# A change to a kernel

A Trainium2 kernel in raw Bass. Each change is traced through the code before it is run; then its result is given, and at the end why.

## The inputs

From the reference program:

~~~python
D_MODEL = 1024
BATCH = 1
SEQ = 256
DEPTH = 2
N_HEADS = 16
HEAD_DIM = D_MODEL // N_HEADS
D_FF = ((8 * D_MODEL // 3 + 127) // 128) * 128
CONV_WIDTH = 3
Q_BLOCK = 128
N_MIXERS = 2
N_MOD = 6
RMS_EPS = 1e-6
N_SB_LAYERS = (DEPTH + 1) // 2
N_FOX_LAYERS = DEPTH // 2
GRID_W = 64
CTX_LEN = 256
N_MIXERS_2 = 4
NORM_EPS = 1e-6
ROPE_THETA = 10000.0
HEAD_DIM_2 = 64
BLOCK = 128
NEG_INF = -1e30
DIFF_HEADS = D_MODEL // (2 * HEAD_DIM_2)
DIFF_V_DIM = 2 * HEAD_DIM_2
DIFF_QK_WIDTH = 2 * DIFF_HEADS * HEAD_DIM_2
DIFF_V_WIDTH = DIFF_HEADS * DIFF_V_DIM
SHORT_CONV_W = 3
WIN_Q_HEADS = D_MODEL // HEAD_DIM_2
WIN_KV_HEADS = 4
WIN_GROUP = WIN_Q_HEADS // WIN_KV_HEADS
WINDOW = 128
SPAN = BLOCK + 2 * WINDOW
CONF_CONV_W = 31
D_FF_2 = -(-(8 * D_MODEL) // (3 * 256)) * 256
_drawn_inputs = setup_inputs
def setup_inputs(seed=0):
    out = dict(first_inputs(seed))
    for name, value in second_inputs(seed + 1).items():
        if name != "x":
            out[name + "_2"] = value
    return out
def setup_inputs(seed=0):
    import zlib
    import numpy as np
    out = dict(_drawn_inputs(seed))
    spreads = {}
    factors = {'g_ffn_post': 2.685,
     'b_conv': 6.979,
     'norm2_2': 3.083,
     'diff_q_norm_2': 8.0,
     'diff_k_norm_2': 8.0,
     'diff_lam_q1_2': 64.0,
     'diff_lam_k1_2': 64.0,
     'diff_lam_q2_2': 8.0,
     'diff_lam_k2_2': 8.0,
     'diff_subln_2': 5.291}
    for name, (base, spread) in spreads.items():
        noise = np.random.default_rng([zlib.crc32(name.encode()), seed]).standard_normal(out[name].shape)
        drawn = base * np.exp(spread * noise) if base else spread * noise
        out[name] = jnp.asarray(drawn.astype(out[name].dtype))
    for name, factor in factors.items():
        out[name] = (out[name] * factor).astype(out[name].dtype)
    return out
~~~

## The kernel

This version passes the check below. Parts that the changes do not touch are left out, as marked.

~~~python
import numpy as np
from contextlib import ExitStack
import concourse.bass as bass
from concourse import mybir
D, S, FF, H, P = 1024, 256, 2816, 16, 128
KT, FT = D // P, FF // P
EPS = 1e-6
NRAW, NSPL = 4, 6
LAYERS = 4
LAM_INIT = 0.8 - 0.6 * float(np.exp(-0.3 * 0))
NEG = -1e30
SM = {}
def _layout():
    at = 0
    for name, n in [("c", 8), ("c2", 8), ("cc", 8)] + [(f"g{l}{k}", 8) for l in range(4) for k in "af"] + \
            [(f"b{l}{p}", 8) for l in range(4) for p in (0, 1, 3, 4)] + \
            [(f"wc{l}{k}", FT) for l in range(2) for k in range(3)] + [(f"bc{l}", FT) for l in range(2)] + \
            [(f"sc{k}", 8) for k in range(3)] + [("bf", 1)]:
        SM[name] = (at, n)
        at += n
    return at
NSM = _layout()
class Queue:
    def __init__(self, eng, sem):
        self.eng, self.sem, self.n, self.seen = eng, sem, 0, {}
    def wait(self, *tokens):
        for sem, value in tokens:
            if self.seen.get(sem.name, 0) < value:
                self.eng.wait_ge(sem, value)
                self.seen[sem.name] = value
    def do(self, f, *tokens):
        self.wait(*tokens)
        self.n += 1
        f(self.eng).then_inc(self.sem, 1)
        return self.sem, self.n
    def quiet(self, f, *tokens):
        self.wait(*tokens)
        f(self.eng)
    def dma(self, f, sem, value, *tokens):
        self.wait(*tokens)
        f(self.eng).then_inc(sem, 16)
        return sem, value
class Slots:
    def __init__(self, items):
        self.items, self.at, self.readers = items, 0, [()] * len(items)
    def take(self):
        i = self.at % len(self.items)
        self.at += 1
        readers, self.readers[i] = self.readers[i], None
        assert readers is not None, "a buffer is taken before it is free"
        return i, self.items[i], readers
    def free(self, i, *tokens):
        self.readers[i] = tokens
def build(nc, A, out):
    f32, f32r = mybir.dt.float32, mybir.dt.float32r
    ALU, ACT, AX = mybir.AluOpType, mybir.ActivationFunctionType, mybir.AxisListType
    stack = ExitStack()
    with stack:
        def sb(name, shape, dt=f32):
            return stack.enter_context(nc.sbuf_tensor(name, shape, dt))
        with nc.sbuf_tensor("att", [P, 10240], f32) as att, nc.sbuf_tensor("oHL", [P, 2, KT, S], f32r) as oHL:
# ... lines 62 to 71 left out
        xn = sb("xn", [P, 2, D])
        tmpt = sb("tmp", [P, 7, 512])
        sm = sb("sm", [P, NSM])
        modc = sb("modc", [P, 6, 8])
# ... lines 76 to 86 left out
        mat = stack.enter_context(nc.psum_tensor("mat", [P, 8, 512], f32))
        sem = lambda n: stack.enter_context(nc.semaphore(n))
        PE, AC, DV, PO, SP = (Queue(e, sem(n)) for e, n in (
            (nc.tensor, "s_pe"), (nc.scalar, "s_act"), (nc.vector, "s_dve"), (nc.gpsimd, "s_pool"), (nc.sync, "s_sp")))
# ... lines 91 to 93 left out
        aH, aL = aHL[:, 0], aHL[:, 1]
        hH, hL = hHL[:, 0], hHL[:, 1]
        oH, oL = oHL[:, 0], oHL[:, 1]
        bank_readers = [() for _ in range(8)]
        tmp = Slots([tmpt[:, i, :] for i in range(7)])
        last_att = [()]
        last_o = [()]
        last_a = [()]
        def bank(b):
            return mat[:, b, :]
        class Banks:
            def __init__(self, ids):
                self.ids, self.at = ids, 0
            def take(self):
                b = self.ids[self.at % len(self.ids)]
                self.at += 1
                return b
        ring = Banks([4, 5, 7])
        mring = Banks([6])
        def load(dst, src, i):
            return SP.dma(lambda e: e.dma_start(dst, src), s_in[i], 16)
# ... lines 115 to 126 left out
        def strict_mask(l_tokens):
            return PO.do(lambda e: e.affine_select(out=msk[:, :], in_=ones[:, :], compare_op=ALU.is_gt, fill=0.0,
                                                   base=0, pattern=[[1, P]], channel_multiplier=-1), *l_tokens)
        t_c = AC.do(lambda e: e.activation(ccol[:, :, :], sm[:, 0:24].rearrange("p (a b) -> p a b", a=3), ACT.Silu), t_sm)
        nraw = [0]
        raw_free = [()] * NRAW
        def fetch(src):
            i = nraw[0] % NRAW
            v = 16 * (nraw[0] // NRAW + 1)
            nraw[0] += 1
            free, raw_free[i] = raw_free[i], None
            assert free is not None, "a slot of the ring is filled before it is free"
            dst = raw[:, i, 0:src.shape[-1]]
            return i, SP.dma(lambda e: e.dma_start(dst, src), s_raw[i], v, *free)
        wseq = []
        for l in range(LAYERS):
            if l < 2:
                wseq += [("wfg", 0)] if l == 1 else []
                wseq += [("qkv%d" % l, 8 + i) for i in range(4)]
                for j in range(4):
                    wseq += [("qkv%d" % l, j), ("qkv%d" % l, 4 + j)]
            elif l == 2:
                wseq += [("qkv2", i) for i in (8, 9, 10, 11, 4, 5, 6, 7, 0, 1, 2, 3)]
# ... lines 150 to 161 left out
        def split_half():
            if nsplit[0] == len(hseq):
                return
            s = nsplit[0] % NSPL
            name, c, half = hseq[nsplit[0]]
            if half == 0:
                part[0] = fetch(A[name][c])
            i, t = part[0]
            nsplit[0] += 1
            if name == "wfg" and half:
                ready.append((s, *ready[-1][1:]))
                return
            src = raw[:, i, 1024 * half:1024 * half + 1024]
            free, split_free[s] = split_free[s], None
            assert free is not None, "a slot is split into before TensorE has done with it"
            hi = AC.do(lambda e: e.activation(whi[:, s, :], src, ACT.Copy), t, *free)
            lo = DV.do(lambda e: e.tensor_tensor(out=wlo[:, s, :], in0=src, in1=whi[:, s, :].bitcast(f32),
                                                 op=ALU.subtract), t, hi, *free)
            if half or name == "wfg":
                raw_free[i] = (lo,)
            ready.append((s, hi, lo, name))
        nused = [0]
        def half_chunk(name):
            s, hi, lo, got = ready[nused[0]]
            assert got == name, (got, name)
            nused[0] += 1
            PE.wait(hi, lo)
            return s, whi[:, s, :], wlo[:, s, :]
        def used(s, token):
            split_free[s] = (token,)
# ... lines 192 to 198 left out
        def mod_step():
# ... lines 200 to 205 left out
            i, t = fetch(A["mod%d" % l][4 * p + q])
            accs = [(0, 0 if l < 2 else 1)] + ([(1, 2)] if l == 2 and p < 2 else [])
            last = None
            for a, c in accs:
                for j in range(2):
# ... lines 211 to 213 left out
                    if kt == 0:
                        last = DV.do(lambda e, src=src, cs=cs, a=a: e.tensor_scalar(acc[:, a, :], src, cs, None, ALU.mult),
                                     t, t_c, *acc_free[a])
                    else:
                        last = DV.do(lambda e, src=src, cs=cs, a=a: e.scalar_tensor_tensor(
                            out=acc[:, a, :], in0=src, scalar=cs, in1=acc[:, a, :], op0=ALU.mult, op1=ALU.add),
                            t, acct[a])
                    acct[a] = last
            raw_free[i] = (last,)
            if q == 3:
                if p in (2, 5):
# ... lines 225 to 230 left out
        def columns(l, p, a, t_acc):
            b = mring.take()
            PE.wait(t_acc, m1, *bank_readers[b])
            for k in range(8):
                f = lambda e, k=k: e.matmul(bank(b)[:, k:k + 1], acc[:, a, k * P:k * P + P], ones[:, 0:1],
                                            start=True, stop=True)
                t = PE.do(f) if k == 7 else PE.quiet(f)
            acc_free[a] = (t,)
            row = (4 if a else 0 if p < 3 else 2) + (p in (1, 4))
# ... lines 240 to 249 left out
        def gate_rows(l, p, t_acc, gi, gtok):
            g = int(p == 5)
            for half in range(2):
                b = mring.take()
                c = slice(512 * half, 512 * half + 512)
                t = PE.do(lambda e: e.matmul(bank(b), ones[:, :], acc[:, 0, c], start=True, stop=True),
                          t_acc, m1, *bank_readers[b])
                t1 = DV.do(lambda e: e.tensor_tensor(out=gtb[:, g, c], in0=bank(b), in1=raw[:, gi, c], op=ALU.add),
                           t, gtok, *gfree[g])
                bank_readers[b] = (t1,)
                if l < 2:
                    c2 = slice(1024 + 512 * half, 1536 + 512 * half)
                    t1 = DV.do(lambda e: e.tensor_tensor(out=gtb[:, g, c], in0=gtb[:, g, c], in1=raw[:, gi, c2],
                                                         op=ALU.mult), t1, gtok)
# ... lines 264 to 267 left out
        def mods(rate, upto):
            mod_debt[0] += rate
            while mod_debt[0] >= 1.0:
                mod_debt[0] -= 1.0
                if nmod[0] < len(modq) and modq[nmod[0]][:2] <= upto:
                    mod_step()
                elif pending:
                    pending.pop(0)()
        def mods_through(l, p):
            while nmod[0] < len(modq) and modq[nmod[0]][:2] <= (l, p):
                mod_step()
            while pending:
                pending.pop(0)()
        stn = [0]
        def cols(n):
            if stn[0] + n > 64:
                stn[0] = 0
            stn[0] += n
            return st[:, stn[0] - n:stn[0]]
        def rstd(ss, n, width, t):
            a = PO.do(lambda e: e.tensor_scalar(ss, ss, 1.0 / n, EPS, ALU.mult, ALU.add), t)
            return PO.do(lambda e: e.tensor_tensor(out=ss, in0=ss, in1=phalf[:, 0:width], op=ALU.pow), a, m2)
        xn_free = [(), ()]
        def norm_rows(src, tsrc):
            tx = []
            for t in range(2):
                ss = cols(1)
                a = AC.do(lambda e: e.activation(xn[:, t, :], src[:, t, :], ACT.Square, accum_out=ss), tsrc[t], *xn_free[t])
                r = rstd(ss, D, 1, a)
                tx.append(DV.do(lambda e: e.tensor_scalar(xn[:, t, :], src[:, t, :], ss, None, ALU.mult), r))
            return tx
        def norm_T(tx, row, dstH, dstL, tmod, wr):
            last = []
            for k2_ in range(4):
                b = ring.take()
                PE.wait(tx[0], t_const, *bank_readers[b])
                for t in range(2):
                    for j in range(2):
                        PE.wait(tx[t])
                        f = lambda e: e.transpose(bank(b)[:, 256 * j + P * t:256 * j + P * t + P],
                                                  xn[:, t, (2 * k2_ + j) * P:(2 * k2_ + j + 1) * P], ident[:, :])
                        if j == t == 1:
                            pt = PE.do(f)
                        else:
                            PE.quiet(f)
                i, tm, fr = tmp.take()
                for j in range(2):
                    kt = 2 * k2_ + j
                    o = tm[:, 256 * j:256 * j + 256]
                    g, h = modc[:, row + 1, kt:kt + 1], modc[:, row, kt:kt + 1]
                    if k2_ % 2:
                        e1 = AC.do(lambda e: e.activation(o, bank(b)[:, 256 * j:256 * j + 256], ACT.Identity,
                                                          bias=h, scale=g), pt, *fr, *tmod)
                    else:
                        e1 = DV.do(lambda e: e.tensor_scalar(o, bank(b)[:, 256 * j:256 * j + 256], g, h,
                                                             ALU.mult, ALU.add), pt, *fr, *tmod)
                bank_readers[b] = (e1,)
                cfree.append(e1)
                last += [split_T(tm.rearrange("p (a b) -> p a b", a=2), e1, dstH[:, 2 * k2_:2 * k2_ + 2, :],
                                 dstL[:, 2 * k2_:2 * k2_ + 2, :], wr)] * 2
                tmp.free(i, *last[-1])
            xn_free[0] = xn_free[1] = (pt,)
            return last
        def split_T(src, t, dh, dl, wr):
            a = AC.do(lambda e: e.activation(dh, src, ACT.Copy), t, *wr)
            b = DV.do(lambda e: e.tensor_tensor(out=dl, in0=src, in1=dh.bitcast(f32), op=ALU.subtract), a, *wr)
            return a, b
        def featmajor(name, th, sH, sL, tiles=2):
            b = bring.take()
            for i in range(tiles):
                s, wh, wl = half_chunk(name)
                wh = wh.rearrange("p (k n) -> p k n", k=8)
                wl = wl.rearrange("p (k n) -> p k n", k=8)
                if i == 0:
                    PE.wait(*bank_readers[b])
                o = bank(b)[:, 256 * i:256 * i + 256]
                for k in range(KT):
                    PE.wait(*th[k])
                    for n, (w, h) in enumerate(((wh, sH), (wh, sL), (wl, sH))):
                        f = lambda e: e.matmul(o, w[:, k, :], h[:, k, :], start=(k == 0 and n == 0),
                                               stop=(k == KT - 1 and n == 2))
                        if k == KT - 1 and n == 2:
                            t = PE.do(f)
                        else:
                            PE.quiet(f)
                used(s, t)
            return b, t
        bring = Banks([4, 7])
        def tokmajor(name, th, sH, sL, nk, first):
            last = first == nk // 2 - 1
            hs = []
            toks = [None, None]
            for j in range(2):
                s, wh, wl = half_chunk(name)
                hs.append((s, wh, wl))
                k = 2 * first + j
                if last and j == 0:
                    continue
                for t in range(2):
                    if first == 0 and j == 0:
                        PE.wait(*bank_readers[2 * t], *bank_readers[2 * t + 1])
                    for jj in (range(2) if last else (j,)):
                        k = 2 * first + jj
                        PE.wait(*th[k])
                        _, wh, wl = hs[jj]
                        for n, (h, w, half) in enumerate([(sH, wh, 0), (sH, wh, 1), (sH, wl, 0), (sH, wl, 1),
                                                          (sL, wh, 0), (sL, wh, 1)]):
                            f = lambda e: e.matmul(
                                mat[:, 2 * t + half, :], h[:, k, P * t:P * t + P], w[:, 512 * half:512 * half + 512],
                                start=(k == 0 and n < 2), stop=(k == nk - 1 and n >= 4))
                            if n == 5 and (jj == 1 or not last):
                                toks[t] = PE.do(f)
                            else:
                                PE.quiet(f)
                if not last:
                    used(s, toks[1])
            if last:
                for s, _, _ in hs:
                    used(s, toks[1])
            return toks
        def post(l, g, t_mm, tgt):
            tx = []
            for t in range(2):
                flat = mat[:, 2 * t:2 * t + 2, :]
                xv = xn[:, t, :].rearrange("p (a b) -> p a b", a=2)
                gv = gtb[:, g, :].rearrange("p (a b) -> p a b", a=2)
                if l < 2:
                    ss = cols(1)
                    a = AC.do(lambda e: e.activation(xv, flat, ACT.Square, accum_out=ss), t_mm[t], *xn_free[t])
                    r = rstd(ss, D, 1, a)
                    b = DV.do(lambda e: e.scalar_tensor_tensor(out=xv, in0=flat, scalar=ss, in1=gv, op0=ALU.mult,
                                                               op1=ALU.mult), r, *tgt)
                else:
                    b = DV.do(lambda e: e.tensor_tensor(out=xv, in0=flat, in1=gv, op=ALU.mult), t_mm[t], *tgt, *xn_free[t])
                c = DV.do(lambda e: e.tensor_tensor(out=x[:, t, :], in0=x[:, t, :], in1=xn[:, t, :], op=ALU.add), b)
                bank_readers[2 * t] = bank_readers[2 * t + 1] = (b,)
                xn_free[t] = (c,)
                tx.append(c)
            gfree[g] = (b,)
            return tx
        tx0 = SP.dma(lambda e: e.dma_start(x[:, :, :], A["x"].rearrange("o (t p) d -> p (o t) d", p=P)), s_in[1], 16)
        tx = [tx0, tx0]
        qT = att[:, 0:2048].rearrange("p (k t) -> p k t", k=8)
        kT = att[:, 2048:4096].rearrange("p (k t) -> p k t", k=8)
        v01 = att[:, 4096:6144].rearrange("p (t d) -> p t d", t=2)
        kT2 = att[:, 2048:6144].rearrange("p (k t) -> p k t", k=8)
        v2 = att[:, 6144:10240].rearrange("p (t d) -> p t d", t=4)
        att_slots = [att[:, 6144 + 384 * i:6144 + 384 * i + 384] for i in range(10)]
        hT_free = [()]
        MOD_RATE = {0: (0.8, 0.4), 1: (0.6, 0.4), 2: (0.7, 0.4), 3: (0.8, 0.0)}
        def value_product(l, th):
            for i in range(4):
                toks = tokmajor("qkv%d" % l, th, hH, hL, KT, i)
                if i < 3:
                    split_half()
                    split_half()
                    mods(MOD_RATE[l][0], (l, 5))
            split_half()
            tv = []
            for tt in range(2):
                dst = v01[:, tt, :].rearrange("p (a b) -> p a b", a=2)
                tv.append(AC.do(lambda e: e.activation(dst, mat[:, 2 * tt:2 * tt + 2, :], ACT.Copy), toks[tt],
                                *last_att[0], *last_a[0]))
                bank_readers[2 * tt] = bank_readers[2 * tt + 1] = (tv[-1],)
            split_half()
            return tv
        def qk_products(l, th, start_attention):
            tq, tk = [], []
            gen = None
            for j in range(4):
                for n, (dst, lst) in enumerate(((qT, tq), (kT, tk))):
                    b, t = featmajor("qkv%d" % l, th, hH, hL)
                    d = dst[:, 2 * j:2 * j + 2, :]
                    src = bank(b).rearrange("p (a b) -> p a b", a=2)
                    split_half()
                    if n == 0:
                        e1 = AC.do(lambda e: e.activation(d, src, ACT.Copy, scale=0.125), t, *last_att[0], *last_a[0])
                    else:
                        e1 = DV.do(lambda e: e.tensor_copy(d, src), t, *last_att[0], *last_a[0])
                    bank_readers[b] = (e1,)
                    lst.append(e1)
                    split_half()
                    mods(MOD_RATE[l][0], (l, 5))
                    if j:
                        next(gen)
                        next(gen)
                if j == 0:
                    gen = start_attention(tq, tk)
            hT_free[0] = (t,)
            for _ in gen:
                mods(MOD_RATE[l][0], (l, 5))
        def values_out(h, aT, ta, tv):
            hp, ht = 64 * (h % 2), h // 2
            if h % 2 == 0:
                obank[0] = obanks.take()
            b = obank[0]
            PE.wait(*ta, *tv)
            if h % 2 == 0:
                PE.wait(*bank_readers[b])
            vh = [v01[:, i, 64 * h:64 * h + 64] for i in range(2)]
            PE.quiet(lambda e: e.matmul(bank(b)[hp:hp + 64, 0:128], vh[0], aT[:, 0:128], start=True, stop=True))
            PE.quiet(lambda e: e.matmul(bank(b)[hp:hp + 64, 128:256], vh[0], aT[:, 128:256], start=True, stop=False))
            t = PE.do(lambda e: e.matmul(bank(b)[hp:hp + 64, 128:256], vh[1], aT[:, 256:384], start=False, stop=True))
            if h % 2:
                last = split_T(bank(b)[:, 0:256], t, oH[:, ht, :], oL[:, ht, :], (*last_o[0], *last_a[0]))
                bank_readers[b] = last
                o_tok[0].append(last)
            return t
        obanks, obank, o_tok = Banks([5]), [None], [()]
        def pipeline(stages, n):
            state = [dict() for _ in range(n)]
            for step in range(n + len(stages) - 1):
                for s_ in range(len(stages) - 1, -1, -1):
                    i = step - s_
                    if 0 <= i < n and stages[s_]:
                        stages[s_](i, state[i])
                yield
        def stick_breaking(tq, tk, tv):
            slots = Slots(att_slots)
            zb, rb = Banks([0, 1]), Banks([2, 3])
            tmask = strict_mask((m1,))
            def scores(h, o):
                hp, ht = 64 * (h % 2), h // 2
                b = zb.take()
                q, k = qT[hp:hp + 64, ht, :], kT[hp:hp + 64, ht, :]
                PE.wait(tq[ht // 2], tk[ht // 2], *bank_readers[b])
                PE.quiet(lambda e: e.matmul(bank(b)[:, 0:256], k[:, 0:128], q[:, 0:256], start=True, stop=True))
                t = PE.do(lambda e: e.matmul(bank(b)[:, 256:384], k[:, 128:256], q[:, 128:256], start=True, stop=True))
                i, z, fr = slots.take()
                o["zi"], o["z"] = i, z
                o["tz"] = AC.do(lambda e: e.activation(z, bank(b)[:, 0:384], ACT.Copy), t, *fr)
                bank_readers[b] = (o["tz"],)
                i2, w, fr2 = slots.take()
                a = DV.do(lambda e: e.scalar_tensor_tensor(out=w, in0=z, scalar=-1.0, in1=z, op0=ALU.mult, op1=ALU.max), o["tz"], *fr2)
                a = AC.do(lambda e: e.activation(w, w, ACT.Exp, scale=-1.0), a)
                a = AC.do(lambda e: e.activation(w, w, ACT.Ln, bias=1.0), a)
                o["wi"], o["w"], o["tw"] = i2, w, a
            def softplus(h, o):
                z, w = o["z"], o["w"]
                a = DV.do(lambda e: e.scalar_tensor_tensor(out=w, in0=z, scalar=0.0, in1=w, op0=ALU.max, op1=ALU.add), o["tw"])
                wd = w.rearrange("p (n t) -> p n t", n=3)[:, 0::2, :]
                o["tw"] = PO.do(lambda e: e.tensor_tensor(out=wd, in0=wd, in1=msk[:, :].unsqueeze(1).to_broadcast([P, 2, P]),
                                                          op=ALU.mult), a, tmask)
            def sums(h, o):
                b = rb.take()
                w, z = o["w"], o["z"]
                PE.wait(o["tw"], t_const, *bank_readers[b])
                PE.quiet(lambda e: e.matmul(bank(b)[:, 0:128], tri_ge[:, :], w[:, 0:128], start=True, stop=True))
                PE.quiet(lambda e: e.matmul(bank(b)[:, 128:256], tri_ge[:, :], w[:, 128:256], start=True, stop=False))
                PE.quiet(lambda e: e.matmul(bank(b)[:, 128:256], ones[:, :], w[:, 256:384], start=False, stop=True))
                t = PE.do(lambda e: e.matmul(bank(b)[:, 256:384], tri_ge[:, :], w[:, 256:384], start=True, stop=True))
                d = DV.do(lambda e: e.tensor_tensor(out=w, in0=z, in1=bank(b)[:, 0:384], op=ALU.subtract), t)
                bank_readers[b] = (d,)
                slots.free(o["zi"], d)
                wd = w.rearrange("p (n t) -> p n t", n=3)[:, 0::2, :]
                d = PO.do(lambda e: e.affine_select(out=wd, in_=wd, compare_op=ALU.is_gt, fill=NEG, base=0,
                                                    pattern=[[0, 2], [1, P]], channel_multiplier=-1), d)
                o["ta"] = AC.do(lambda e: e.activation(w, w, ACT.Exp), d)
            def values(h, o):
                t = values_out(h, o["w"], (o["ta"],), tv)
                slots.free(o["wi"], t)
                last_att[0] = (t,)
            return pipeline([scores, softplus, None, sums, None, values], H)
        def forgetting(tq, tk, tv, tcum):
            slots = Slots(att_slots)
            sbk, tbk = Banks([0, 1]), Banks([2, 3])
            a = PO.do(lambda e: e.tensor_scalar(msk[:, :], ones[:, :], -1.0, None, ALU.add), *last_att[0])
            tmask = PO.do(lambda e: e.affine_select(out=msk[:, :], in_=msk[:, :], compare_op=ALU.is_ge, fill=NEG,
                                                    base=0, pattern=[[-1, P]], channel_multiplier=1), a)
            def scores(h, o):
                hp, ht = 64 * (h % 2), h // 2
                b = sbk.take()
                q, k = qT[hp:hp + 64, ht, :], kT[hp:hp + 64, ht, :]
                eh = ident[0:H, h:h + 1].to_broadcast([H, P])
                PE.wait(tq[ht // 2], tk[ht // 2], tmask, tcum, t_const, *bank_readers[b])
                for c, t0, s0 in ((0, 0, 0), (128, 128, 0), (256, 128, 128)):
                    dst = bank(b)[:, c:c + P]
                    PE.quiet(lambda e: e.matmul(dst, q[:, t0:t0 + P], k[:, s0:s0 + P], start=True, stop=False))
                    f = lambda e: e.matmul(dst, eh, ncum[:, s0:s0 + P], start=False, stop=(c == 128))
                    PE.quiet(f)
                    if c != 128:
                        f2 = lambda e: e.matmul(dst, ident[:, :], msk[:, :], start=False, stop=True)
                        t = PE.do(f2) if c == 256 else PE.quiet(f2)
                nm, rs = cols(2), cols(2)
                a = DV.do(lambda e: e.tensor_reduce(nm[:, 0:1], bank(b)[:, 0:128], AX.X, ALU.max, negate=True), t)
                a = DV.do(lambda e: e.tensor_reduce(nm[:, 1:2], bank(b)[:, 128:384], AX.X, ALU.max, negate=True), t)
                i, p, fr = slots.take()
                a2 = AC.do(lambda e: e.activation(p[:, 0:128], bank(b)[:, 0:128], ACT.Exp, bias=nm[:, 0:1],
                                                  accum_out=rs[:, 0:1]), a, *fr)
                a2 = AC.do(lambda e: e.activation(p[:, 128:384], bank(b)[:, 128:384], ACT.Exp, bias=nm[:, 1:2],
                                                  accum_out=rs[:, 1:2]), a)
                bank_readers[b] = (a2,)
                o.update(p=p, pi=i, rs=rs, t=a2)
            def normalise(h, o):
                p, rs = o["p"], o["rs"]
                a = DV.do(lambda e: e.reciprocal(rs, rs), o["t"])
                DV.do(lambda e: e.tensor_scalar(p[:, 0:128], p[:, 0:128], rs[:, 0:1], None, ALU.mult), a)
                o["t"] = DV.do(lambda e: e.tensor_scalar(p[:, 128:384], p[:, 128:384], rs[:, 1:2], None, ALU.mult), a)
            def turn(h, o):
                p = o["p"]
                b = tbk.take()
                PE.wait(o["t"], *bank_readers[b])
                for c in (0, 128):
                    PE.quiet(lambda e, c=c: e.transpose(bank(b)[:, c:c + P], p[:, c:c + P], ident[:, :]))
                t = PE.do(lambda e: e.transpose(bank(b)[:, 256:384], p[:, 256:384], ident[:, :]))
                slots.free(o["pi"], t)
                i, w, fr = slots.take()
                o["w"], o["wi"] = w, i
                o["ta"] = DV.do(lambda e: e.tensor_copy(w, bank(b)[:, 0:384]), t, *fr)
                bank_readers[b] = (o["ta"],)
            def values(h, o):
                t = values_out(h, o["w"], (o["ta"],), tv)
                slots.free(o["wi"], t)
                last_att[0] = (t,)
            return pipeline([scores, normalise, None, turn, None, values], H)
        def forget_logits(th):
            b, tp = featmajor("wfg", th, hH, hL, tiles=1)
            used(half_chunk("wfg")[0], tp)
            split_half()
            split_half()
            i2, w2, f2 = tmp.take()
            z, y = w2[0:H, 0:256], w2[0:H, 256:512]
            bf = sm[0:H, SM["bf"][0]:SM["bf"][0] + 1]
            a = DV.do(lambda e: e.tensor_scalar(z, bank(b)[0:H, 0:256], bf, None, ALU.add), tp, *f2)
            bank_readers[b] = (a,)
            d = DV.do(lambda e: e.scalar_tensor_tensor(out=y, in0=z, scalar=-1.0, in1=z, op0=ALU.mult, op1=ALU.max), a)
            d = AC.do(lambda e: e.activation(y, y, ACT.Exp, scale=-1.0), d)
            d = AC.do(lambda e: e.activation(y, y, ACT.Ln, bias=1.0), d)
            g = DV.do(lambda e: e.scalar_tensor_tensor(out=z, in0=z, scalar=0.0, in1=y, op0=ALU.min, op1=ALU.subtract), d)
            r = DV.do(lambda e: e.tensor_tensor_scan(out=y, data0=one_row, data1=z, initial=0.0, op0=ALU.mult,
                                                     op1=ALU.subtract), g, m1)
            r = DV.do(lambda e: e.tensor_copy(ncum[:, :], y), r)
            tmp.free(i2, r)
            return r
        def out_product(name, th, nch, sH, sL, rate, upto):
            for i in range(nch):
                t = tokmajor(name, th, sH, sL, 2 * nch, i)
                if i < nch - 1:
                    split_half()
                    split_half()
                    mods(rate, upto)
            return t
        def differential(th, tmod):
            i0, tb, f0 = tmp.take()
            t_tab = SP.dma(lambda e: e.dma_start(tb, A["rope"]), s_in[4], 16, *f0)
            i1, gb_, f1 = tmp.take()
            t_g = SP.dma(lambda e: e.dma_start(gb_[:, 0:256], A["qkg"].to_broadcast([P, 256])), s_in[5], 16, *f1)
            tv_ = tb[:, 0:256].rearrange("p (c t d) -> p c t d", c=2, t=2)
# ... lines 616 to 623 left out
            tr.append(tkg)
            tmp.free(i0, *tr)
            tmp.free(i1, *tr)
            tc = None
            cx = att[:, 8192:10240].rearrange("p (t d) -> p t d", t=2)
            tcx = SP.dma(lambda e: e.dma_start(cx, A["ctx"].rearrange("o (t p) d -> p (o t) d", p=P)), s_in[6], 16,
                         *last_att[0], *last_a[0])
            kgain = kgt[:, :]
            units, turns = [], []
            order = [(2, 0), (2, 1), (1, 0), (1, 1), (0, 0), (0, 1)]
            for g, (kind, half) in enumerate(order):
                toks = range(2) if kind == 0 else range(4)
                bs = [(2 * (g % 2) if kind == 0 else 0) + t for t in toks]
                for q in range(2):
                    for t in toks:
                        if q == 0:
                            PE.wait(*bank_readers[bs[t]])
                    hs = [half_chunk("qkv2") for _ in range(2)]
                    for t in toks:
                        if t == 2 and tc is None:
                            tc = norm_T(norm_rows(cx, [tcx, tcx]), 4, oH, oL, tmod, (*last_o[0], *last_a[0]))
                            lam = lam_value()
                        sH, sL, tt, tk_ = (hH, hL, t, th) if t < 2 else (oH, oL, t - 2, tc)
                        for p2 in range(2):
                            _, wh, wl = hs[p2]
                            wh = wh.rearrange("p (k n) -> p k n", k=2)
                            wl = wl.rearrange("p (k n) -> p k n", k=2)
                            for j in range(2):
                                k = 4 * q + 2 * p2 + j
                                PE.wait(*tk_[k])
                                for n, (h_, w_) in enumerate(((sH, wh), (sH, wl), (sL, wh))):
                                    f = lambda e: e.matmul(bank(bs[t]), h_[:, k, P * tt:P * tt + P], w_[:, j, :],
                                                           start=(k == 0 and n == 0), stop=(k == KT - 1 and n == 2))
                                    if p2 == 1 and j == 1 and n == 2:
                                        tp = PE.do(f)
                                    else:
                                        PE.quiet(f)
                        if q == 1:
                            units.append((kind, half, t, bs[t], tp))
                    for s_, _, _ in hs:
                        used(s_, tp)
# ... lines 665 to 675 left out
            while turns:
                turns.pop(0)()
            last_o[0] = (tp,)
            return tp, lam
        tqk = {"q": [], "k": [], "v": []}
        def head_norm(kind, half, t, b, tp):
            if kind == 2:
                e1 = AC.do(lambda e: e.activation(v2[:, t, 512 * half:512 * half + 512], bank(b), ACT.Copy), tp,
                           *last_att[0], *last_a[0], xn_free[0][0])
                bank_readers[b] = (e1,)
                tqk["v"].append(e1)
                return None
            i, y, fr = tmp.take()
            ss = cols(8)
            a = AC.do(lambda e: e.activation(y, bank(b), ACT.Square), tp, *fr)
            a = DV.do(lambda e: e.tensor_reduce(ss, y.rearrange("p (h d) -> p h d", h=8), AX.X, ALU.add), a)
            return i, y, ss, rstd(ss, 64, 8, a)
        def head_scale(kind, half, t, b, tp, normed):
            i, y, ss, r = normed
            a = DV.do(lambda e: e.tensor_tensor(out=y.rearrange("p (h d) -> p h d", h=8),
                                                in0=bank(b).rearrange("p (h d) -> p h d", h=8),
                                                in1=ss.unsqueeze(2).to_broadcast([P, 8, 64]), op=ALU.mult), r)
            bank_readers[b] = (a,)
            return a
        def head_rope(kind, half, t, b, tp, normed, tr, kgain):
            i, y, ss, r, a = normed
            i2, w, fr2 = tmp.take()
            yv, wv = (q_.rearrange("p (h d) -> p h d", h=8) for q_ in (y, w))
            if t >= 2:
                a = DV.do(lambda e: e.tensor_tensor(out=wv, in0=yv, in1=kgain.unsqueeze(1).to_broadcast([P, 8, 64]),
                                                    op=ALU.mult), a, *fr2, *tr)
            else:
# ... lines 708 to 719 left out
                a = DV.do(lambda e: e.tensor_tensor(out=w, in0=w, in1=y, op=ALU.add), b1, c1)
            tmp.free(i, a)
            def turn():
                b2 = ring.take()
                PE.wait(a, t_const, *bank_readers[b2])
                for j in range(4):
                    f = lambda e: e.transpose(bank(b2)[:, P * j:P * j + P], w[:, P * j:P * j + P], ident[:, :])
                    if j == 3:
                        pt = PE.do(f)
                    else:
                        PE.quiet(f)
                tmp.free(i2, pt)
                dst = (qT if kind == 0 else kT2)[:, 4 * half:4 * half + 4, P * t:P * t + P]
                e1 = AC.do(lambda e: e.activation(dst, bank(b2).rearrange("p (a b) -> p a b", a=4), ACT.Copy), pt,
                           *last_att[0], *last_a[0])
                bank_readers[b2] = (e1,)
                tqk["qk"[kind]].append(e1)
            return turn
        def lam_value():
            i, y, fr = tmp.take()
            lm = cols(4)
            t = SP.dma(lambda e: e.dma_start(y[:, 0:256], A["lam"].to_broadcast([P, 256])), s_in[7], 16, *fr)
            y4 = y[:, 0:256].rearrange("p (n c d) -> p n c d", n=2, c=2)
            w = y[:, 256:384].rearrange("p (n d) -> p n d", n=2)
            a = DV.do(lambda e: e.tensor_tensor(out=w, in0=y4[:, :, 0], in1=y4[:, :, 1], op=ALU.mult), t)
            a = DV.do(lambda e: e.tensor_reduce(lamc[:, 0:2], w, AX.X, ALU.add), a)
            tmp.free(i, a)
            a = AC.do(lambda e: e.activation(lamc[:, 0:2], lamc[:, 0:2], ACT.Exp), a)
            a = DV.do(lambda e: e.tensor_tensor(out=lamc[:, 2:3], in0=lamc[:, 1:2], in1=lamc[:, 0:1], op=ALU.subtract), a)
            return DV.do(lambda e: e.tensor_scalar(lamc[:, 2:3], lamc[:, 2:3], -LAM_INIT, None, ALU.add), a)
        lamc = sb("lamc", [P, 4])
        def diff_attention(tlam):
            sbk, tbk, obk = Banks([0, 1, 2, 3]), Banks([4, 5]), Banks([7])
            slots = tmp
            tall = (*tqk["q"], *tqk["k"])
            def scores(n, o):
# ... lines 756 to 759 left out
                for m in range(2):
                    g = 8 * m + h
                    hp, ht = 64 * (g % 2), g // 2
                    b = sbk.take()
                    bs.append(b)
                    tt.append(PE.do(lambda e: e.matmul(bank(b), qT[hp:hp + 64, ht, P * t:P * t + P], kT2[hp:hp + 64, ht, :],
                                                       start=True, stop=True), *tall, *bank_readers[b]))
                for m in range(2):
                    a = DV.do(lambda e: e.tensor_reduce(nm[:, m:m + 1], bank(bs[m]), AX.X, ALU.max, negate=True), tt[m])
                    i, y, fr = slots.take()
                    a = AC.do(lambda e: e.activation(y, bank(bs[m]), ACT.Exp, bias=nm[:, m:m + 1],
                                                     accum_out=rs[:, m:m + 1]), a, *fr)
                    bank_readers[bs[m]] = (a,)
                    es.append((i, y, a))
                o.update(es=es, rs=rs)
            def combine(n, o):
                rs, (i0, y0, a0), (i1, y1, a1) = o["rs"], *o["es"]
                a = DV.do(lambda e: e.reciprocal(rs, rs), a0, a1)
                a = DV.do(lambda e: e.tensor_tensor(out=rs[:, 1:2], in0=rs[:, 1:2], in1=lamc[:, 2:3], op=ALU.mult), a, tlam)
                b = DV.do(lambda e: e.tensor_scalar(y0, y0, rs[:, 0:1], None, ALU.mult), a)
                b = DV.do(lambda e: e.scalar_tensor_tensor(out=y0, in0=y1, scalar=rs[:, 1:2], in1=y0, op0=ALU.mult,
                                                           op1=ALU.add), b)
                slots.free(i1, b)
                o["t"] = b
            def turn(n, o):
                i0, y0, _ = o["es"][0]
                b = tbk.take()
                PE.wait(o["t"], t_const, *bank_readers[b])
                for j in range(4):
                    f = lambda e, j=j: e.transpose(bank(b)[:, P * j:P * j + P], y0[:, P * j:P * j + P], ident[:, :])
                    t = PE.do(f) if j == 3 else PE.quiet(f)
                o["ta"] = AC.do(lambda e: e.activation(y0, bank(b), ACT.Copy), t)
                bank_readers[b] = (o["ta"],)
            def values(n, o):
                h, t = n // 2, n % 2
                i0, y0, _ = o["es"][0]
                b = obk.take()
                PE.wait(o["ta"], *tqk["v"], *bank_readers[b])
                for j in range(4):
                    f = lambda e, j=j: e.matmul(bank(b)[:, 0:P], y0[:, P * j:P * j + P], v2[:, j, P * h:P * h + P],
# ... lines 800 to 828 left out
            for k2_ in range(4):
                b = ring.take()
                PE.wait(*tn, *bank_readers[b])
                for j in range(2):
                    for t in range(2):
# ... lines 834 to 842 left out
        o_done = [None, None]
        def short_conv(th):
            buf = att[:, 0:2 * 2 * 258].rearrange("p (b i t) -> p b i t", b=2, i=2)
            tz = DV.do(lambda e: e.memset(att[:, 0:1032], 0.0), *last_att[0], *last_a[0])
# ... lines 847 to 889 left out
            return last, tb
        def ffn(l, th):
            free_a = (*last_a[0], *last_att[0], *last_o[0])
            rate = MOD_RATE[l][1]
# ... lines 894 to 981 left out
        SP.dma(lambda e: e.dma_start(out.rearrange("o (t p) d -> p (o t) d", p=P), x[:, :, :]), s_out, 16, *tx)
        SP.wait((s_out, 16))
def kernel(**inputs):
    import concourse.bacc as _bacc
    from concourse import mybir as _mybir
    from concourse.bass_utils import run_bass_kernel_spmd as _run
    I = {k: np.asarray(v) for k, v in inputs.items() if k.startswith(("win_", "cf_")) is False}
    def feat(w):
        return np.ascontiguousarray(w.reshape(8, P, -1, 2, P).transpose(2, 1, 3, 0, 4)).reshape(-1, P, 2048)
    def tok(w):
        return np.ascontiguousarray(w.reshape(-1, 2, P, 1024).transpose(0, 2, 1, 3)).reshape(-1, P, 2048)
    def tok512(w):
        return np.ascontiguousarray(w.reshape(2, 4, P, -1, 512).transpose(3, 0, 2, 1, 4)).reshape(-1, P, 2048)
    def cols(v):
        return np.ascontiguousarray(v.reshape(-1, P).T)
# ... lines 997 to 1061 left out
    for name, a in arrays.items():
        feed["in_" + name] = a
        A[name] = nc.dram_tensor("in_" + name, a.shape, _mybir.dt.from_np(a.dtype), kind="ExternalInput").ap()
    o = nc.dram_tensor("out_0_dram", (1, S, D), _mybir.dt.float32, kind="ExternalOutput").ap()
# ... lines 1066 to 1069 left out
~~~

## The check

Each version is built for the chip and then run in the instruction-level simulator with its race detector on. The run must end, and the outputs must be finite and agree with the reference within bounds. A version can fail by a data race, a semaphore race, a deadlock, NaN or inf, wrong values, a read of memory that it has not written, or a refusal by the build. The simulator fills memory that was never written with NaN and refuses most reads of bytes that still belong to an earlier tile.

## Change 1, to the kernel above

~~~diff
--- before.py
+++ after.py
@@ -332,7 +332,7 @@
             a = AC.do(lambda e: e.activation(dh, src, ACT.Copy), t, *wr)
             b = DV.do(lambda e: e.tensor_tensor(out=dl, in0=src, in1=dh.bitcast(f32), op=ALU.subtract), a, *wr)
             return a, b
-        def featmajor(name, th, sH, sL, tiles=2):
+        def featmajor(name, th, sH, sL, tiles=2, between=None):
             b = bring.take()
             for i in range(tiles):
                 s, wh, wl = half_chunk(name)
@@ -351,6 +351,8 @@
                         else:
                             PE.quiet(f)
                 used(s, t)
+                if i == 0 and between:
+                    between()
             return b, t
         bring = Banks([4, 7])
         def tokmajor(name, th, sH, sL, nk, first):
@@ -436,10 +438,13 @@
             gen = None
             for j in range(4):
                 for n, (dst, lst) in enumerate(((qT, tq), (kT, tk))):
-                    b, t = featmajor("qkv%d" % l, th, hH, hL)
+                    def between():
+                        split_half()
+                        if gen:
+                            next(gen)
+                    b, t = featmajor("qkv%d" % l, th, hH, hL, between=between)
                     d = dst[:, 2 * j:2 * j + 2, :]
                     src = bank(b).rearrange("p (a b) -> p a b", a=2)
-                    split_half()
                     if n == 0:
                         e1 = AC.do(lambda e: e.activation(d, src, ACT.Copy, scale=0.125), t, *last_att[0], *last_a[0])
                     else:
@@ -448,8 +453,7 @@
                     lst.append(e1)
                     split_half()
                     mods(MOD_RATE[l][0], (l, 5))
-                    if j:
-                        next(gen)
+                    if gen:
                         next(gen)
                 if j == 0:
                     gen = start_attention(tq, tk)
@@ -458,22 +462,22 @@
                 mods(MOD_RATE[l][0], (l, 5))
         def values_out(h, aT, ta, tv):
             hp, ht = 64 * (h % 2), h // 2
-            if h % 2 == 0:
-                obank[0] = obanks.take()
-            b = obank[0]
+            half = (h // 2) % 2
+            ob = mat[:, 5, 256 * half:256 * half + 256]
             PE.wait(*ta, *tv)
             if h % 2 == 0:
-                PE.wait(*bank_readers[b])
+                PE.wait(*(bank_readers[5] if h < 4 else o_half[half]))
             vh = [v01[:, i, 64 * h:64 * h + 64] for i in range(2)]
-            PE.quiet(lambda e: e.matmul(bank(b)[hp:hp + 64, 0:128], vh[0], aT[:, 0:128], start=True, stop=True))
-            PE.quiet(lambda e: e.matmul(bank(b)[hp:hp + 64, 128:256], vh[0], aT[:, 128:256], start=True, stop=False))
-            t = PE.do(lambda e: e.matmul(bank(b)[hp:hp + 64, 128:256], vh[1], aT[:, 256:384], start=False, stop=True))
+            PE.quiet(lambda e: e.matmul(ob[hp:hp + 64, 0:128], vh[0], aT[:, 0:128], start=True, stop=True))
+            PE.quiet(lambda e: e.matmul(ob[hp:hp + 64, 128:256], vh[0], aT[:, 128:256], start=True, stop=False))
+            t = PE.do(lambda e: e.matmul(ob[hp:hp + 64, 128:256], vh[1], aT[:, 256:384], start=False, stop=True))
             if h % 2:
-                last = split_T(bank(b)[:, 0:256], t, oH[:, ht, :], oL[:, ht, :], (*last_o[0], *last_a[0]))
-                bank_readers[b] = last
+                last = split_T(ob, t, oH[:, ht, :], oL[:, ht, :], (*last_o[0], *last_a[0]))
+                o_half[half] = last
+                bank_readers[5] = (*o_half[0], *o_half[1])
                 o_tok[0].append(last)
             return t
-        obanks, obank, o_tok = Banks([5]), [None], [()]
+        o_half, o_tok = [(), ()], [()]
         def pipeline(stages, n):
             state = [dict() for _ in range(n)]
             for step in range(n + len(stages) - 1):
~~~

### Trace

**Step 1. The hunks.**
- `featmajor` gains `between=None`, called after tile 0's `used(s, t)`. It touches the instruction order while bank 4 or 7 holds half a product.
- `qk_products` defines `between()` (one `split_half()`, one `next(gen)` if `gen`) and passes it. The `split_half()` after the product goes, and the first `next(gen)` moves into `between`. This touches the slots of `whi`/`wlo` and the attention pipeline.
- `values_out` drops `obanks`/`obank`. It writes `ob = mat[:, 5, 256*half : 256*half+256]` with `half = (h//2) % 2`, waits `bank_readers[5]` for `h < 4` and `o_half[half]` afterwards, and sets `o_half[half]` and `bank_readers[5]`.

**Step 2. Does the earlier `split_half` find its slot free?**
Tile 0 ends with `used(s, t)`, which sets `split_free[s] = (token,)`, and `between()` runs after it. One half is consumed, then one is refilled; the second `split_half` still follows the second tile. The old order was two consumed, then two refilled. The assertion "a slot is split into before TensorE has done with it" therefore sees a token, and `hi` waits for a PE token of a matmul already issued, so no cycle is formed. Calls to `fetch` keep their sequence.

**Step 3. Does the pipeline find `tq`/`tk` in time when it advances inside a product?**
`gen` is None throughout j=0, so the calls are skipped. Six products at j=1..3 then give two steps each, steps 0 to 11, as before. j=1 runs heads 0..3, whose index `ht // 2` is 0, appended at j=0. j=2 opens with step 4, scores(4): `ht`=2, index 1, appended at j=1. j=3 opens with step 8, index 2, appended at j=2. Step 12 comes after the loop, when index 3 exists. Every lookup has its entry, even from inside `between`.

**Step 4. Does attention inserted between two tiles disturb the product's PSUM group?**
Tile 0 has already ended with `stop=(k == KT - 1 and n == 2)`. Tile 1 opens its own group with `start`. Inserted matmuls use banks 0 to 3 and 5, while `bring` holds 4 and 7. No inserted instruction writes the product's bank. `between` does not call `mods`.

**Step 5. Can `start=True` in one half of bank 5 lose the other half's sums?**
A start clears has-written bits, not data, over the bank in the quadrants written. Each head issues its three matmuls consecutively: one single, then a start/accumulate pair at columns 128:256 of its half. No group of another head is open between the pair. Finished data in the other half is kept. The operands keep 64 partitions at 0 or 64 and 256 columns, 1 KiB of a 2 KiB bank.

**Step 6. First trips of the bank 5 waits.**
h=0 and h=1 write half 0, with h=0 waiting `bank_readers[5]`. At h=1 `split_T(ob, ...)` reads all 128 partitions: ScalarE into `oH`, then VectorE into `oL`. Then `o_half[0] = last` and `bank_readers[5]` holds both tokens. h=2 has `h < 4`, so PE waits for that split before writing half 1. At h=3 the split reads half 1 and sets `o_half[1]`. So far every write follows the last read of the bank. On layer 1 the first four heads take the same branch.

**Step 7. The trip at h=4.**
`half = (4//2) % 2 = 0`, and the wait is `o_half[0]`, the split at h=1. The split at h=3, on ScalarE and VectorE, reads columns 256:512 of the same bank and the same partitions. The old line waited for `bank_readers[b]`, the most recent split, so that wait has been removed. Bytes are disjoint, yet the Trainium skill states that a TensorE write and a ScalarE or VectorE read in one bank and quadrant collide even at disjoint columns, with no arbitration by the hardware. h=4 writes partitions 0..63, and the split reads them too. Does some other wait cover it?

**Step 8. A middle trip where no product lies between: h=8 in `stick_breaking`.**
`values(h)` is emitted at step h+5, `sums(h)` at h+3, `scores(h)` at h, latest stage first. Step 12 issues `values(7)`, whose split reads half 1, then `sums(9)`, then `softplus(11)`, then `scores(12)`. Step 13 begins with `values(8)`, half 0. PE waits after the split of head 7:
- `sums(9)`: `o["tw"]`, from GpSimd at step 10; `bank_readers[b]` of its bank, the subtraction of `sums(7)` at step 10.
- `scores(12)`: `bank_readers[b]`, `tz` of head 10, step 10; `tq`/`tk` older.
- `values(8)`: `ta` of head 8, the Exp emitted in `sums(8)` at step 11; `tv`; `o_half[0]`, the split of head 5 at step 10.

All of these tokens precede head 7's split in their queues, so none implies its two reads. A `columns` call from `mods` might add a later VectorE token, but only when one falls due. `mods` can also run only `mod_step` or nothing, so it is no ordering for every head. Parts of `mod_step` and `columns` are left out.

**Step 9. Is the overlap only theoretical?**
After the Exp of head 8, ScalarE still has scores(11)'s copy, Exp and Ln (the first Exp waiting on VectorE) before it reaches the split of head 7. PE needs only that earlier Exp plus `sums(9)` and `scores(12)` to reach `values(8)`. The VectorE half of the split comes later still, since it waits for ScalarE's half. The collision window is therefore wide, and nothing orders the two even if one run spaced them apart. Head 9, on partitions 64..127, has no bank wait at all and meets the same question.

**Step 10. The rest.**
`bank_readers[5]` after the last head carries both halves' tokens, so a later user of bank 5 through `ring` waits for both. `forgetting` uses the same `values_out`, and its stages leave the same gap: `values(8)` waits `ta` from `turn(8)`, issued before the split of head 7. `obanks` and `obank` have no printed use left. The writes of `oH`/`oL` keep their guards and go to distinct `ht`.

**Step 11. Weighing.**
Slots, lookups, PSUM bits and operand shapes hold. The fault is the wait narrowed from bank to half-bank from h=4 on: TensorE writes bank 5 while ScalarE and VectorE may read it in the same quadrants. It is met first in layer 0's attention. The forecast is a data race by PSUM bank conflict; the remaining doubt is whether the detector tracks PSUM by bank or only by bytes, in which case the halves look disjoint.

Verdict before the run: it fails with a data race (chance of passing: 22 in 100).

### Result

The version failed with a data race.

~~~text
PsumBankConflict: PSUM bank conflict (core 0): Activation READ(mat) and the earlier PE WRITE(mat) both use PSUM bank 5, partitions 0-31, and nothing orders them: the earlier instruction is PE instruction #523 and engine Activation is only synchronized with PE instructions through #490.
Prior Instruction I-1149 :  PE Matmult out=[dt.float32@mat_set+2688:[[4096, 64], [1, 128]]] in=[dt.float32@att_set+9856:[[10240, 128], [1, 128]], dt.float32@att_set+5376:[[10240, 128], [1, 64]]] start_tensor_calc=False stop_tensor_calc=True tile_size=(128, 64) tile_position=(0, 0)  update:S[s_pe]++1
Current Instruction I-1077 : ACT Activation wait:S[s_pe]>=52 out=[dt.float32r@oHL_set+256:[[4096, 128], [1, 256]]] in=[dt.float32@mat_set+2816:[[4096, 128], [1, 256]], 0, 1, 0] func=ActivationFunctionType.Copy  update:S[s_act]++1
~~~

## Trying a fix

Step 7 found it. PE's output offset 2688 is bank 5, columns 128:256, and `att` offset 5376 is h=4's second value tile. Activation reads offset 2816 into `oHL` offset 256: h=3's split. The even-head wait must be `bank_readers[5]`, the whole bank.

~~~diff
--- before.py
+++ after.py
@@ -467,5 +467,5 @@
             PE.wait(*ta, *tv)
             if h % 2 == 0:
-                PE.wait(*(bank_readers[5] if h < 4 else o_half[half]))
+                PE.wait(*bank_readers[5])
             vh = [v01[:, i, 64 * h:64 * h + 64] for i in range(2)]
             PE.quiet(lambda e: e.matmul(ob[hp:hp + 64, 0:128], vh[0], aT[:, 0:128], start=True, stop=True))
~~~

Each even head now waits for the ScalarE and VectorE reads of the preceding odd head's split, and the following odd head inherits that through PE order. Both mixers use this line. The awaited split depends only on PE work already issued, so no cycle should form. The alternating halves and the attention step inside a product stay. The remaining risk is a second fault hidden behind the first, in `between` or in a left-out line, which looks small. Chance of passing: 92 in 100.

The patched version passed the check.

The passing run confirms that waiting on `bank_readers[5]` at every even head orders bank 5, and it shows no second fault; the patched version was not run on a chip. The patch cures the fault. It gives up the overlap of an even head's matmuls with the preceding split's reads, which the halves were meant to allow, and keeps `between`. `o_half` now serves only to build `bank_readers[5]`.

## Why change 1 failed

The deciding rule, stated by the check's message and by the Trainium skill's PSUM page, is that two engines may not use one bank and quadrant unordered, even where their bytes are disjoint. Before the change `PE.wait(*bank_readers[b])` named the latest split of the bank. A chip would be harmed whenever the two accesses overlap: the page measured `PSUM_COLLISION` and wrong reads, disjoint columns included.

The trace in hindsight. Step 7 decided it, naming head 4's write against head 3's split; step 8 checked the missing order on head 8 against head 7, and its stage numbers recount correctly.

Step 9 is false at "Head 9 ... meets the same question". Head 9 waits for `ta` from `sums(9)`, issued in step 12 of the pipeline after `values(7)`. That Exp follows the split's copy on ScalarE and, through `d`, its subtraction on VectorE, so head 9 is ordered.

Step 8 is also wrong that `mods` can run only `mod_step` or nothing, since it may run `pending.pop(0)()`; its remark on `columns` rested on left-out lines. The result settles step 11's doubt: the detector works by bank and partitions. The first run reported only the pair in layer 0, not the same gap in `forgetting` (step 10); the patched version's wait covers both.

To carry over. When a change splits one PSUM bank into halves used in turn, check that TensorE's writes and the ScalarE or VectorE accesses of the whole bank in those quadrants are still ordered, by a direct wait or through other waits, and not just those on the same columns.
